# A change to a kernel

A Trainium2 kernel in Tile. Each change is traced through the code before it is run; then its result is given, and at the end why.

## The inputs

From the reference program:

~~~python
D_MODEL = 1024
BATCH = 1
SEQ = 1024
DEPTH = 2
HEAD_DIM = 64
DSW_GROUPS = ((128, 1), (512, 4), (2048, 16))
DSW_HEADS_PER_GROUP = 4
DSW_HEADS = DSW_HEADS_PER_GROUP * len(DSW_GROUPS)
SB_HEADS = D_MODEL // (4 * HEAD_DIM)
W_A = DSW_HEADS * HEAD_DIM
W_B = SB_HEADS * HEAD_DIM
OUT_A = DSW_HEADS_PER_GROUP * HEAD_DIM
OUT_B = W_B
N_IN = 3 * W_A + 3 * W_B + 2 * D_MODEL
BLOCK = 128
D_FF = 2816
CONV_WIDTH = 3
RMS_EPS = 1e-6
kernel_name = "hybrid_dilated_stickbreaking_gated_block"
_drawn_inputs = setup_inputs
def setup_inputs(seed: int = 0) -> dict:
    key = jax.random.key(seed)
    ks = jax.random.split(key, 12)
    f32 = jnp.float32
    x = jax.random.normal(ks[0], (BATCH, SEQ, D_MODEL), f32)
    norm1 = 1.0 + 0.05 * jax.random.normal(ks[1], (DEPTH, D_MODEL), f32)
    w_in = jax.random.normal(ks[2], (DEPTH, D_MODEL, N_IN), f32) * D_MODEL ** -0.5
    b_gate = 0.01 * jax.random.normal(ks[3], (DEPTH, 2 * D_MODEL), f32)
    w_br = jax.random.normal(ks[4], (DEPTH, OUT_A + OUT_B, D_MODEL), f32) * OUT_A ** -0.5
    w_o = jax.random.normal(ks[5], (DEPTH, D_MODEL, D_MODEL), f32) * D_MODEL ** -0.5
    norm2 = 1.0 + 0.05 * jax.random.normal(ks[6], (DEPTH, D_MODEL), f32)
    w_up = jax.random.normal(ks[7], (DEPTH, D_MODEL, 2 * D_FF), f32) * D_MODEL ** -0.5
    conv_w = jax.random.normal(ks[8], (DEPTH, CONV_WIDTH, D_FF), f32) * CONV_WIDTH ** -0.5
    conv_b = 0.01 * jax.random.normal(ks[9], (DEPTH, D_FF), f32)
    w_down = jax.random.normal(ks[10], (DEPTH, D_FF, D_MODEL), f32) * D_FF ** -0.5
    norm_f = 1.0 + 0.05 * jax.random.normal(ks[11], (D_MODEL,), f32)
    return {"x": x, "norm1": norm1, "w_in": w_in, "b_gate": b_gate, "w_br": w_br, "w_o": w_o,
            "norm2": norm2, "w_up": w_up, "conv_w": conv_w, "conv_b": conv_b, "w_down": w_down,
            "norm_f": norm_f}
def setup_inputs(seed=0):
    import zlib
    import numpy as np
    out = dict(_drawn_inputs(seed))
    spreads = {}
    factors = {'b_gate': 25.687, 'conv_b': 7.577}
    for name, (base, spread) in spreads.items():
        noise = np.random.default_rng([zlib.crc32(name.encode()), seed]).standard_normal(out[name].shape)
        drawn = base * np.exp(spread * noise) if base else spread * noise
        out[name] = __import__('jax').numpy.asarray(drawn.astype(out[name].dtype))
    for name, factor in factors.items():
        out[name] = (out[name] * factor).astype(out[name].dtype)
    return out
~~~

## The kernel

This version passes the check below. Parts that the changes do not touch are left out, as marked.

~~~python
import concourse.bass as bass
import concourse.tile as tile
from concourse import mybir
from concourse._compat import with_exitstack
from concourse.masks import make_identity
F32 = mybir.dt.float32
F32R = mybir.dt.float32r
I32 = mybir.dt.int32
BF16 = mybir.dt.bfloat16
AF = mybir.ActivationFunctionType
ALU = mybir.AluOpType
PSUM = bass.MemoryType.PSUM
DRAM = bass.MemoryType.DRAM
P = 128
T = 1024
D = 1024
KD = D // P
HF = 512
# ... lines 19 to 32 left out
GROUPS = (2, 2, 3, 4)
# ... lines 34 to 46 left out
def trunk_kernel(ctx, tc, x, norm1, w_in, b_gate, w_br, w_o, norm2, w_up, conv_w, conv_b, w_down, norm_f, out, depth=None, probe=None):
# ... lines 48 to 52 left out
    sb = ctx.enter_context(tc.tile_pool(name="sb", bufs=1))
# ... lines 54 to 86 left out
    xs = [dr.tile([P, KD, HF], F32, name=f"xs{n}") for n in range(2)]
    gs = dr.tile([KD, 2, P, 2, HF], F32, name="gs")
    gd = dr.tile([NF // 2, 7, P, 2, HF], F32, name="gd")
# ... lines 90 to 94 left out
    def kept_product(key):
        if key not in first_half_product:
            first_half_product[key] = dr.tile([P, HF], F32, name="q1")
# ... lines 98 to 101 left out
        return sb.tile([P, 512], dtype, tag="pt", bufs=PT, name=name)
    def big(name, dtype=F32):
        return sb.tile([P, 2, T], dtype, tag="e8", bufs=6, name=name)
    def quarter(name, dtype=F32, c=HF):
        return sb.tile([P, 2048 // c, c], dtype, tag="xa", bufs=4, name=name)
    def split(hi, lo, src):
        act.copy(hi, src)
        dve.tensor_tensor(lo, src, f32(hi), ALU.subtract)
    def weights(src, cols, place=None):
# ... lines 111 to 113 left out
        for r in range(0, KD, per):
            raw = sb.tile([P, per, cols], F32, tag="wr", bufs=NRAW, name="w_raw")
# ... lines 116 to 121 left out
            split(hi, lo, raw)
            got += [(hi[:, i, :], lo[:, i, :]) for i in range(per)]
        return got
    def product(o, pairs, first=True, last=True, share=False):
        n = len(pairs)
        quantum = 2 * 512 // o.shape[-1]
        for i, ((lh, ll), (rh, rl)) in enumerate(pairs):
            pe.matmul(o, lh, rh, start=(first and i == 0), stop=False, skip_group_check=share)
# ... lines 130 to 133 left out
    def drive(side, main, ratio, lead=0):
        due = 0.0
        for _ in range(lead):
            next(main, 0)
        for _ in side:
            due += ratio
            while due >= 1.0:
                due -= 1.0
                if next(main, 0) == 0:
# ... lines 143 to 145 left out
    def abreast(*gens):
        gens = list(gens)
        while gens:
            for g in list(gens):
                if next(g, 0) == 0:
# ... lines 151 to 153 left out
    def relay(*units, primed=False):
        if not primed:
            next(units[0])
        for i, u in enumerate(units):
            if i + 1 < len(units):
                next(units[i + 1])
            yield from u
    class Dense:
# ... lines 162 to 177 left out
        def ready(self, unit, most=1):
            while most and unit[3] < (READY if unit[2] else 1):
                next(unit[1])
                unit[3] += 1
                most -= 1
        def at(self, ahead, f):
            self.later.setdefault(self.count + ahead, []).append(f)
# ... lines 185 to 187 left out
        def fetch(self):
            def there(i):
                return i < 16 and {"N11", f"1{i // 8}", f"2{i // 8}", "v1", "v2"} <= self.done
            while self.kq < self.scored + 2 and there(self.kq):
                fetch_kq(self.kq)
                self.at(LEAD, lambda i=self.kq: self.done.add(f"F{i}"))
# ... lines 194 to 203 left out
        def step(self):
            while True:
# ... lines 206 to 220 left out
                word = next(self.now[1], 0)
# ... lines 222 to 226 left out
                elif word == "turn" or not self.now[2]:
# ... lines 228 to 255 left out
    def attend(dense, items):
        late = None
        for i, (name, first, rest, rate, make) in enumerate(items):
            if i == 0:
                dense.until(first)
# ... lines 261 to 269 left out
            for m, (t, p) in enumerate(micro):
                seq.append(t)
                if m == 0 and late:
                    seq.append(late)
                if m >= 1:
                    seq.append(micro[m - 1][1])
# ... lines 276 to 286 left out
            if pending or i + 1 == len(items):
                seq.append(late)
                late = None
            gap = max(1.0, len(seq) * 0.7 / max(1, len(nxt)))
            at = 0.0
            for j, f in enumerate(seq):
                if nxt and j >= at:
                    nxt.pop(0)()
                    at += gap
# ... lines 296 to 314 left out
    def new_h(n):
        H[n] = [
            sb.tile([P, KD, HF], F32R, tag=f"hh{n}", name=f"hh{n}"),
            sb.tile([P, KD, HF], F32R, tag=f"hl{n}", name=f"hl{n}"),
        ]
    X = [None, None]
    def new_x(n):
        X[n] = [quarter(f"x{n}") for _ in range(2)]
    def xc(n, e, sub=slice(0, HF)):
# ... lines 324 to 328 left out
    def x_in(n, h):
        if h == 0:
            X[n] = [None, None]
        X[n][h] = quarter(f"x{n}")
        nc.sync.dma_start(X[n][h], xs[n][:, 4 * h : 4 * h + 4, :])
    ACC = [None, None]
    def norm_add(n, e, first=False, sub=slice(0, HF), adds=None):
        if first:
            ACC[n] = sb.tile([P, HF], F32, tag="ql", bufs=2, name="nrm")
        acc = ACC[n]
        acc = acc[:, sub]
        sq = acc if first else small("sq")[:, sub]
        act.activation(sq, xc(n, e, sub), AF.Square)
        if not first:
            (adds or (dve if e % 3 == 1 else pool)).tensor_tensor(acc, acc, sq, ALU.add)
    def gain_in(n, e, sub=slice(0, HF)):
        x = xc(n, e, sub)
        act.mul(x, x, g1[:, 0, e : e + 1])
    def table(func, after):
        junk = sb.tile([P, 1], F32, tag="junk", name="junk")
        act.activation(junk, after, func, bias=eps[:, 0:1], scale=0.0)
    S, B = {}, {}
    def kept_f32(n, e):
        i = e % 4
        if n == 0 or e < 2:
            if e % 2 == 0:
                B[n, e] = sb.tile([P, 2, HF], F32, **(dict(tag="ot") if n else dict(tag="p4", bufs=4)), name="b_f32")
                B[n, e], B[n, e + 1] = B[n, e][:, 0, :], B[n, e][:, 1, :]
        elif e < 7:
            B[n, e] = small("b_f32")
        else:
            B[n, e] = sb.tile([P, HF], F32, tag="bias", name="b_f32")
        return B[n, e]
    def new_s(t):
        hi, lo = big("t_hi", F32R), big("t_lo", F32R)
        S[t] = [tuple(x.rearrange("p a (b c) -> p (a b) c", c=HF)[:, i, :] for x in (hi, lo)) for i in range(4)]
    def first_sum():
        new_s(3)
        for i in range(4):
            s3 = small("s3")
            dve.tensor_tensor(s3, B[0, 4 + i], B[0, i], ALU.subtract)
            split(*S[3][i], s3)
            yield
    def norm(n, gain, tag, then=None, keep=False):
# ... lines 373 to 389 left out
        for e in range(KD):
            hf = kept_f32(n, e) if keep else small("hf")
# ... lines 392 to 394 left out
            (pool if e % 2 and not (keep and n) else dve).tensor_tensor(lo, hf, f32(hi), ALU.subtract)
            if e < KD - 1:
                yield
    R = {}
# ... lines 399 to 405 left out
    def values_part(vt, w, ms):
        for m in ms:
            o = bank("ps", "v_ps")
            for j in range(2):
# ... lines 410 to 413 left out
                for k in range(KD):
                    hh, hl = h_part(n, k)
                    pairs.append(((hh[:, tok], hl[:, tok]), w[k]))
# ... lines 417 to 422 left out
            dve.tensor_tensor(vv[:, :, :, 64:128], ov, f32(vv[:, :, :, 0:64]), ALU.subtract)
            yield
    def keys_half(kt, w, n):
        o = bank("ps", "k_ps")
        yield from product(o, [(w[k], h_part(n, k)) for k in range(KD)])
        ka, kb = (kt[:, i, n * HF : (n + 1) * HF] for i in range(2))
        act.copy(ka[0:64], o[0:64])
        act.copy(kb[64:128], o[64:128])
        dve.tensor_tensor(ka[64:128], o[0:64], f32(ka[0:64]), ALU.subtract)
        dve.tensor_tensor(kb[0:64], o[64:128], f32(kb[64:128]), ALU.subtract)
        yield
    def queries_half(q, w, n, scale):
        qt, ql = q
        o = bank("ps", "q_ps")
        yield from product(o, [(w[k], h_part(n, k)) for k in range(KD)])
        qa, qb, la, lb = (a[:, i, n * HF : (n + 1) * HF] for a in (qt, ql) for i in range(2))
# ... lines 439 to 441 left out
        dve.scalar_tensor_tensor(la[0:64], o[0:64], scale, f32(qa[0:64]), ALU.mult, ALU.subtract)
        dve.scalar_tensor_tensor(lb[64:128], o[64:128], scale, f32(qb[64:128]), ALU.mult, ALU.subtract)
# ... lines 444 to 480 left out
    def parts(src, n, name):
        hi, lo = small(name + "h", F32R), small(name + "l", F32R)
        with tc.high_priority(offset=AHEAD):
            split(hi[:, :n], lo[:, :n], src[:, :n])
# ... lines 485 to 491 left out
    def stick_item(pr, s, qp):
# ... lines 493 to 518 left out
        def turn(kb):
            tp = bank("t", "sb_t")
            todo = blocks(kb)
            for c, (j, a) in enumerate(todo):
                pe.transpose(tp[:, c * P : c * P + P], rows[a][:, (kb + j) * P : (kb + j + 1) * P], ident)
            shared[kb] = parts(tp, len(todo) * P, "sb")
# ... lines 525 to 546 left out
    def near_item(pr, s):
# ... lines 548 to 550 left out
            R["on"] = sb.tile([P, 2, T], F32, tag="xa", bufs=4, name="on")
        q, k, vt, on, st = R["q0", pr], R["k0", pr], R["v0"], R["on"], R["st0", pr]
        slot = 2 * pr + s
        got, shared = {}, {}
        def score(m):
            if m == 0:
                shared["bias"] = sb.tile([P, 512], F32, tag="bias", name="bias0")
                dve.tensor_scalar(shared["bias"][:, 0:256], base0, SLOPES[slot], None, ALU.mult)
# ... lines 559 to 561 left out
            todo = []
            for j in range(2):
# ... lines 564 to 567 left out
                todo.append((b, c, zz))
            for b, c, zz in todo:
                pp = got[b // 4][:, 256 * (b % 4) + c : 256 * (b % 4) + 256]
                nm = st[:, 0, s, b : b + 1]
                dve.tensor_tensor_reduce(pp, zz, shared["bias"][:, c:256], 1.0, 3e38, ALU.add, ALU.min, nm)
# ... lines 573 to 582 left out
        def apply(i, some, n, first, last):
            if first:
# ... lines 585 to 587 left out
            for kb, bs in some:
                c0, nb = (bs[0] - 4 * n) * P, len(bs) * P
                for p in (0, 1):
                    pe.matmul(
# ... lines 592 to 594 left out
                        start=(first and w == 0 and p == 0),
# ... lines 596 to 599 left out
            if last:
                fold(on[64 * s : 64 * s + 64, pr, n * HF : (n + 1) * HF], o)
# ... lines 602 to 613 left out
        ):
            for i, some in enumerate(sets):
                micro.append(
# ... lines 617 to 634 left out
    def far_item(dense, pr, s, r, share):
        i = 8 * pr + 4 * s + r
        slot = 2 * pr + s
        if s == 0 and r == 0:
            R["st1", pr] = sb.tile([P, 2, 2, 2, 4], F32, tag="st1", bufs=2, name="st1")
            R["ot", pr] = None
# ... lines 641 to 644 left out
                bias = share["bias"] = sb.tile([P, 2, 256], F32, tag="bias", name="bias1")
# ... lines 646 to 674 left out
            pe.transpose(tp[:, 2 * P : 3 * P], pt[:, 384 + 256 * g : 512 + 256 * g], ident)
            shared[g] = parts(tp, 384, "p1")
        def apply(g):
            if r % 2 == 0 and g == 0:
                share["o"] = bank("o", "o1")
            o, oc, vt = share["o"], 256 * (r % 2), R["v", i][:, g]
            for p in (0, 1):
                pe.matmul(o[:, oc : oc + 256], vt[:, 0:P], shared[g][p][:, 0:256], start=(r % 2 == 0 and g == 0 and p == 0), stop=False, skip_group_check=True)
            for p in (0, 1):
                pe.matmul(o[:, oc + P : oc + 256], vt[:, P:256], shared[g][p][:, 256:384], start=False, stop=(r % 2 == 1 and g == 1 and p == 1), skip_group_check=True)
            if g == 1:
                dense.applied = i + 1
            if r % 2 == 1 and g == 1:
                if R["ot", pr] is None:
                    R["ot", pr] = sb.tile([P, T], F32, tag="ot", name="ot")
                fold(R["ot", pr][64 * s : 64 * s + 64, 512 * (r // 2) : 512 * (r // 2) + 512], o)
                if s == 1 and r == 3:
                    join(pr)
        return [score], [(lambda g=g: turn(g), lambda g=g: apply(g)) for g in range(2)]
    def near_stats(pr):
        sn = R["sn", pr] = sb.tile([P, 2, 2, 2, 4], F32, tag="sn", bufs=1, name="sn")
        nc.sync.dma_start(sn.rearrange("j a s n r -> j (a s) n r"), tok_view(dn[pr]))
    def factors(pr):
        sn, st = R["sn", pr], R["st1", pr]
        nat, far_ = (t.rearrange("j a s n r -> j a (s n r)") for t in (sn, st))
        w = sb.tile([P, 6, 16], F32, tag="sw", bufs=1, name="sw")
        f = R["f", pr] = sb.tile([P, 2, 2, 2, 4], F32, tag="sf", bufs=1, name="sf")
        ff = f.rearrange("j a s n r -> j a (s n r)")
        dve.tensor_tensor(w[:, 0, :], nat[:, 0, :], far_[:, 0, :], ALU.min)
        dve.tensor_tensor(w[:, 1, :], w[:, 0, :], nat[:, 0, :], ALU.subtract)
        dve.tensor_tensor(w[:, 2, :], w[:, 0, :], far_[:, 0, :], ALU.subtract)
        act.activation(w[:, 1:3, :], w[:, 1:3, :], AF.Exp)
        dve.tensor_tensor(w[:, 3, :], w[:, 1, :], nat[:, 1, :], ALU.mult)
        dve.tensor_tensor(w[:, 4, :], w[:, 2, :], far_[:, 1, :], ALU.mult)
        dve.tensor_tensor(w[:, 3, :], w[:, 3, :], w[:, 4, :], ALU.add)
        dve.reciprocal(w[:, 5, :], w[:, 3, :])
        dve.tensor_tensor(ff[:, 0, :], w[:, 1, :], w[:, 5, :], ALU.mult)
        dve.tensor_tensor(ff[:, 1, :], w[:, 2, :], w[:, 5, :], ALU.mult)
        R["fx", pr] = []
        for a in range(2):
            fx = sb.tile([P, 2, 4, 2, 64], F32, tag="p4", bufs=4, name="fx")
            for s in range(2):
                pool.tensor_copy(fx[:, :, :, s, :], f[:, a, s, :, :].unsqueeze(3).to_broadcast([P, 2, 4, 64]))
            R["fx", pr].append(fx.rearrange("p n r s c -> p n r (s c)"))
    def join(pr):
        fx, on, ot = R["fx", pr], R["on"], R["ot", pr]
        spread = []
        for n in range(2):
            for a in range(2):
                o = bank("to"[n], "j_ps")
                for r in range(4):
                    pe.matmul(o[:, r * P : (r + 1) * P], fx[a][:, n, r, :], ident, start=True, stop=True, skip_group_check=True)
                spread.append(o.rearrange("p (r j) -> p r j", r=4))
        mine = on[:, pr, :].rearrange("p (n j r) -> p n r j", n=2, r=4)
        other = ot.rearrange("p (r n j) -> p n r j", r=4, n=2)
        for n in range(2):
            t = small("jn").rearrange("p (r j) -> p r j", r=4)
            dve.tensor_tensor(t, other[:, n], spread[2 * n + 1], ALU.mult)
            dve.tensor_tensor(mine[:, n], mine[:, n], spread[2 * n], ALU.mult)
            dve.tensor_tensor(mine[:, n], mine[:, n], t, ALU.add)
    def half(n, k):
        return [(H[n][0][:, 4 * k + i, :], H[n][1][:, 4 * k + i, :]) for i in range(4)]
    def piece(src):
        hi = sb.tile([P, 512], F32R, tag="wh", bufs=4, name="w_hi")
        lo = sb.tile([P, 512], F32R, tag="wl", bufs=4, name="w_lo")
        split(hi, lo, src)
        return hi, lo
    def seven(o, w, b, first, last):
        for i, (rh, rl) in enumerate(b):
            c = slice(i * P, (i + 1) * P)
            pe.matmul(o, w[0][:, c], rh, start=(first and i == 0), stop=False, skip_group_check=True)
            pe.matmul(o, w[0][:, c], rl, start=False, stop=False, skip_group_check=True)
            pe.matmul(o, w[1][:, c], rh, start=False, stop=(last and i == 3), skip_group_check=True)
            if i == 1:
# ... lines 749 to 784 stand in the diff
    def zeros():
        none = sb.tile([P, 4, 256], F32, tag="ot", name="none")
        pool.memset(none, 0.0)
        for pr in range(2):
            for g in range(2):
                nc.sync.dma_start(tk[pr][:, :, 6 * g, :].rearrange("r p c -> p r c"), none)
    def pair(dense, l, offs, tiled, put):
        key = offs[0]
        def view(x, n=None):
            return x.rearrange("p (r j) -> p r j", r=4) if tiled else x
        def grid(o):
            return o.rearrange("p (j r) -> p r j", r=4) if tiled else o
        def ahead():
            w = weights(w_in[l][:, offs[0] : offs[0] + P], P)
            yield
            t, f = small("q1s"), small("rf")
            o = bank("ps", "r_ps")
            yield from product(o, [(w[k], h_part(1, k)) for k in range(4)])
            act.copy(view(t), grid(o))
            nc.sync.dma_start(kept_product(key), t)
            yield
            o = bank("ps", "r_ps")
            yield from product(o, [(w[k], h_part(1, k)) for k in range(4, KD)])
            dve.tensor_tensor(view(f), view(t), grid(o), ALU.add)
            put(0, 1, f, False)
            yield
        return (ahead, *pair_rest(dense, l, offs, put, view, grid, kept_product(key)))
    def pair_rest(dense, l, offs, put, view, grid, kept):
        raw = []
        def load():
            raw.append(sb.tile([P, 4, 512], F32, tag="ql", bufs=2, name="in_a"))
            for c in range(2):
                nc.sync.dma_start(
                    raw[0][:, 2 * c : 2 * c + 2, :].rearrange("p a (k n) -> p (a k) n", n=P),
                    w_in[l][:, offs[c] : offs[c] + P].rearrange("(k p) n -> p k n", p=P),
                )
        def run():
            if not raw:
                assert dense.loads.pop(0) is load
# ... lines 824 to 851 stand in the diff
            dve.tensor_tensor(view(u5), view(u1), grid(pc), ALU.add)
            w4 = piece(a22)
            if dense.loads:
                dense.loads.pop(0)()
            dense.last(0)
            yield "turn"
            yield
            yield from seven(pa, w7, S[3], False, True)
            dve.tensor_tensor(view(u5), view(u5), grid(pa), ALU.add)
            put(1, 0, u5, False)
            yield "turn"
            yield
            yield from seven(pc, w3, half(0, 1), False, True)
            dve.tensor_tensor(view(r2), view(r2), grid(pc), ALU.add)
            put(0, 0, r2, False)
            dense.last(1)
            yield "turn"
            yield
            for word in seven(pa, w4, S[4], False, True):
                yield "turn"
                yield
            dve.tensor_tensor(view(u1), view(u1), grid(pa), ALU.add)
            put(1, 1, u1, False)
            yield
        return run, load
    def pair_kq(dense, l, g, pr):
        off = 256 * g + P * pr
        def put(c, n, x, psum):
            hi = small("kq_h", F32R)
            lo = small("kq_l", F32R) if psum else x.bitcast(F32R)
            hv, lv, xv = (t if t is x and psum else t.rearrange("p (r j) -> p r j", r=4) for t in (hi, lo, x))
            if c:
                act.mul(hv, xv, -SCALE)
                dve.scalar_tensor_tensor(lv, xv, -SCALE, f32(hv), ALU.mult, ALU.subtract)
            else:
                act.copy(hv, xv)
                dve.tensor_tensor(lv, xv, f32(hv), ALU.subtract)
            for src, kind in ((hv, 2), (lv, 1)) if c else ((hv, 3), (lv, 4)):
                there = tk[pr][:, :, 6 * (g - 1) + kind, n * P : (n + 1) * P]
                nc.sync.dma_start(there.rearrange("r p j -> p r j"), f32(src))
            if (c, n) == (1, 1):
                dense.done.add(f"{g}{pr}")
        return pair(dense, l, (OFF_KA + off, OFF_QA + off), True, put)
    def pair_v(dense, l, g):
        def turn(c, n, f):
            tp = bank("s", "v_t")
            for r in range(4):
                pe.transpose(tp[:, r * P : (r + 1) * P], f[:, r * P : (r + 1) * P], ident)
            for r in (0, 2):
                tw = tp[:, r * P : (r + 2) * P].rearrange("p (r h c) -> p r h c", r=2, h=2)
                vv = small("vv", F32R).rearrange("p (r h c) -> p r h c", r=2, h=2)
                act.copy(vv[:, :, :, 0:64], tw)
                dve.tensor_tensor(vv[:, :, :, 64:128], tw, f32(vv[:, :, :, 0:64]), ALU.subtract)
                for h in range(2):
                    there = tv[c][h, r : r + 2, :, g - 1, n * P : (n + 1) * P]
                    nc.sync.dma_start(there.rearrange("r p c -> p r c"), f32(vv[:, :, h, :]))
            if (c, n) == (1, 1):
                dense.done.add(f"v{g}")
        def put(c, n, x, psum):
            f = x
            if psum:
                f = small("vf")
                act.copy(f.rearrange("p (r j) -> p r j", r=4), x)
            dense.at(4, lambda: turn(c, n, f))
        off = OFF_VA + 256 * g
        return pair(dense, l, (off, off + P), True, put)
    def pair_gate(dense, l, e):
        def put(c, n, x, psum):
            t = x
            if psum:
                t = small("gt")
                act.copy(t, x)
            nc.sync.dma_start(gs[e, n, :, c, :], t)
        return pair(dense, l, (OFF_G + e * P, OFF_G + D + e * P), False, put)
# ... lines 926 to 929 left out
        yield from product(o, [(w[k], h_part(n, k)) for k in range(KD)])
# ... lines 931 to 933 left out
    def residual_in():
        for n in range(2):
            for c in range(4):
                xr = sb.tile([P, T], F32, tag="ql", bufs=2, name="xr")
                t0 = n * HF + c * P
# ... lines 939 to 945 left out
    def mixer(l, pending):
        R.clear()
# ... lines 948 to 950 left out
        next(vectors)
# ... lines 952 to 962 left out
        dense.loads = [load for _, _, load in order]
        dense.side = [({"B02"}, zeros)] * (l == 0) + block_sums()
        def kq(name, pr, after, off, scale):
            offk, offq = (OFF_KB, OFF_QB) if name == "b" else (OFF_KA, OFF_QA)
            return [
                (None, after, keys(("k" + name, pr), l, offk + off), False),
                (name + str(pr), after, queries(("q" + name, pr), l, offq + off, scale), False),
            ]
        dense.main = [
            *kq("b", 1, set(), P, SCALE),
            ("v0", set(), values("v0", l, OFF_VA), False),
            *kq("0", 0, {"B07s"}, 0, -SCALE),
            *kq("0", 1, {"B17s"}, P, -SCALE),
            (None, {"N11s"}, vs[1][1](), True),
            *((None, {"N11s"}, kqs[g, 0][1](), True) for g in (1, 2)),
            (None, {"N11s"}, vs[2][1](), True),
            *((None, {"N11s"}, kqs[g, 1][1](), True) for g in (1, 2)),
        ]
        items = []
        for pr in range(2):
            for i in range(8):
                needs = ["b1"] if pr else []
                items.append((f"B{pr}{i}", needs, [], RATE[0], lambda pr=pr, i=i: stick_item(pr, i // 4, i % 4)))
        for pr in range(2):
            for s in range(2):
                items.append((f"N{pr}{s}", [f"0{pr}"], ["v0"], RATE[1], lambda pr=pr, s=s: near_item(pr, s)))
        for pr in range(2):
            share = {}
            for i in range(8):
                if i % 4 == 0:
                    share = {}
                items.append((f"T{pr}{i}", [f"F{8 * pr + i}"], [], RATE[2 + pr], lambda pr=pr, i=i, share=share: far_item(dense, pr, i // 4, i % 4, share)))
        attend(dense, items)
        oh = {}
        def branches():
            ob = sb.tile([P, 2, T], F32, tag="xa", bufs=4, name="ob_in")
            nc.sync.dma_start(ob, obd)
            R["ob"] = ob
        def in_two(nm):
            for src in (R["ob" if nm == "b" else "on"],):
                hi, lo = big("oh_" + nm, F32R), big("ol_" + nm, F32R)
                for n in range(2):
                    for c in range(2):
                        sl = slice(n * HF, (n + 1) * HF)
                        split(hi[:, c, sl], lo[:, c, sl], src[:, c, sl])
                oh[nm] = (hi, lo)
        branches()
        todo = [(n, e0 + i) for e0 in range(0, KD, 2) for n in range(2) for i in range(2)]
        gts, wbs, late = {}, [], []
        def gate_in(i):
            if i < len(todo):
                n, e = todo[i]
                gt = gts[i] = sb.tile([P, 2, HF], F32, tag="p4", bufs=4, name="gin")
                nc.sync.dma_start(gt, gs[e, n])
                for ab in range(2):
                    act.activation(gt[:, ab, :], gt[:, ab, :], AF.Sigmoid, bias=bg[:, 0, ab * KD + e : ab * KD + e + 1])
        def branch_in(i):
            if i < len(todo):
                e, wb = todo[i][1], big("br_w", F32R)
                raw = sb.tile([P, 4, 256], F32, tag="wr", bufs=NRAW, name="br_raw")
                nc.sync.dma_start(raw, w_br[l].rearrange("(k p) n -> p k n", p=P)[:, :, e * P : (e + 2) * P])
                parts_ = [[wb[:, h, 512 * q : 512 * q + 512].rearrange("p (k n) -> p k n", k=2) for h in range(2)] for q in range(2)]
                for q in (1, 0):
                    split(*parts_[q], raw[:, 2 * q : 2 * q + 2, :])
                wbs.append(parts_)
        def merged(n, e, m):
            act.copy(H[n][0][:, e, :], m)
            pool.tensor_tensor(H[n][1][:, e, :], m, f32(H[n][0][:, e, :]), ALU.subtract)
        residual = residual_in() if l == 0 else iter(())
        wo = [wo_chunk(l, n, e) for n in range(2) for e in range(KD)]
        for i in range(3):
            gate_in(i)
        dense.hooks = [lambda: in_two("b"), lambda: branch_in(0)]
        dense.finish()
# ... lines 1037 to 1043 stand in the diff
        seen = {}
        for i, ab in order:
            n, e = todo[i]
            sl = slice(n * HF, (n + 1) * HF)
            if i not in seen:
                if e == 0:
                    new_h(n)
                if i % 4 == 0:
                    wb = wbs.pop(0)
                if l and i in X_AT:
                    x_in(X_AT.index(i) // 2, X_AT.index(i) % 2)
            gt = gts[i]
            ec = slice((e % 2) * P, (e % 2 + 1) * P)
            if "ab"[ab] not in oh:
                in_two("a")
            o = bank("st"[ab], "br_ps")
            (wh, wl), (xh, xl) = wb[ab], oh["ab"[ab]]
            for _ in product(o, [((wh[:, c, ec], wl[:, c, ec]), (xh[:, c, sl], xl[:, c, sl])) for c in range(2)]):
                pass
            with tc.high_priority(offset=AHEAD):
                dve.tensor_tensor(gt[:, ab, :], gt[:, ab, :], o, ALU.mult)
            seen[i] = seen.get(i, 0) + 1
            if seen[i] == 1:
                continue
# ... lines 1068 to 1073 stand in the diff
            if i % 4 == 1:
                branch_in(i + 3)
            next(residual, None)
        merged(*late.pop(0))
        for _ in residual:
            pass
        table(AF.Sqrt, gt[:, 1, 0:1])
        S.clear()
        def first_half():
            yield from norm(0, g2[:, 0, :], "t", keep=True)
            yield from first_sum()
        drive(first_half(), relay(*wo, primed=True), 2.5, 36)
        return norm(1, g2[:, 0, :], "t", AF.Gelu, True)
    def ffn(l, pending, final):
        C, due, now = {}, {}, [0, 0]
        def at(ahead, f):
            due.setdefault(now[0] + ahead, []).append(f)
        def new_c(j):
            if j == 1:
                C[j] = [small("cv"), small("cv")]
                return None
            c = sb.tile([P, 2, HF], F32, **(dict(tag="ql", bufs=2) if j == 0 else dict(tag="p4", bufs=4) if j % 2 else dict(tag="ot")), name="cv")
            C[j] = [c[:, 0, :], c[:, 1, :]]
            return c.rearrange("p a b -> p (a b)")
        def taps(j):
            return [cw[:, i, j : j + 1] for i in range(3)], cb[:, 0, j : j + 1]
        def conv(j, u):
            tap, bias = taps(j)
            c = new_c(j)
            act.activation(c, u, AF.Identity, bias=bias, scale=tap[2])
            yield
            dve.scalar_tensor_tensor(c[:, 1:], u[:, 0 : T - 1], tap[1], c[:, 1:], ALU.mult, ALU.add)
            dve.scalar_tensor_tensor(c[:, 2:], u[:, 0 : T - 2], tap[0], c[:, 2:], ALU.mult, ALU.add)
            yield
            act.activation(c, c, AF.Gelu)
            yield
        def conv_half(j, n, o, halo):
            tap, bias = taps(j)
            if n == 0:
                new_c(j)
            c = C[j][n]
            act.activation(c, o, AF.Identity, bias=bias, scale=tap[2])
            dve.scalar_tensor_tensor(c[:, 1:], o[:, 0 : HF - 1], tap[1], c[:, 1:], ALU.mult, ALU.add)
            dve.scalar_tensor_tensor(c[:, 2:], o[:, 0 : HF - 2], tap[0], c[:, 2:], ALU.mult, ALU.add)
            if n == 0:
                dve.tensor_copy(halo, o[:, HF - 2 : HF])
            else:
                dve.scalar_tensor_tensor(c[:, 0:1], halo[:, 1:2], tap[1], c[:, 0:1], ALU.mult, ALU.add)
                dve.scalar_tensor_tensor(c[:, 0:2], halo, tap[0], c[:, 0:2], ALU.mult, ALU.add)
            act.activation(c, c, AF.Gelu)
        def gated(j, n, v):
            c = C[j][n]
            dve.tensor_tensor(c, c, v, ALU.mult)
            later = (2, 3, 4, 5, 7) if j == 1 else (3, 5, 7, 9, 11) if j == NF - 1 else (1, 4, 7, 11, 14)
            def less(dst, a, b):
                return lambda: pool.tensor_tensor(dst, a, b, ALU.subtract)
            if j % 2 == 0:
                c11, c12 = C[j]
                if n == 0:
                    at(3, lambda: spill(j, 0, c11))
                else:
                    at(4, less(c11, c12, c11))
                    at(6, lambda: spill(j, 5, c11))
            elif n == 1:
                s1, c12 = C[j - 1]
                c21 = C[j][0]
                at(1, less(c12, c, c12))
                at(1, less(s1, c, s1))
                at(later[0], lambda: spill(j, 6, c))
                at(later[1], lambda: spill(j, 2, c12))
                at(later[1], less(c, c21, s1))
                at(later[2], lambda: spill(j, 1, s1))
                at(later[3], lambda: spill(j, 4, c21))
                at(later[4], lambda: spill(j, 3, c))
        def spill(j, i, src):
            g = sb.tile([P, 2, HF], F32R, tag="p4", bufs=4, name="g")
            split(g[:, 0, :], g[:, 1, :], src)
            nc.sync.dma_start(gd[j // 2, i], f32(g))
        def chain(units):
            for _ in range(READY):
                next(units[0])
            for i, u in enumerate(units):
                now[1] = i
                then = units[i + 1] if i + 1 < len(units) else iter(())
                next(then, None)
                for word in u:
                    if word == "turn":
                        next(then, None)
# ... lines 1162 to 1167 left out
        def before(steps, n):
            while now[1] < n and next(steps, 0) != 0:
# ... lines 1170 to 1181 left out
        def up_plain(j, order, turns, extra):
# ... lines 1183 to 1188 left out
            for i, parts_ in enumerate(order):
                also = extra.get(i, iter(()))
                for _ in abreast(*(part(j, vv, n, w[vv], halo) for vv, n in parts_)):
                    next(also, None)
# ... lines 1193 to 1197 left out
        def sums():
            new_s(1)
            new_s(2)
            for i in range(4):
                b11, b12, b21, b22 = B[1, i], B[0, i], B[1, 4 + i], B[0, 4 + i]
                dve.tensor_tensor(b11, b12, b11, ALU.subtract)
                split(*S[1][i], b11)
                yield
                dve.tensor_tensor(b12, b22, b11, ALU.subtract)
                split(*S[2][i], b12)
                yield
                dve.tensor_tensor(b22, b21, b12, ALU.subtract)
                yield
        def last_sum():
            S[4] = half(0, 0)
            for i in range(4):
                split(*S[4][i], B[0, 4 + i])
                yield
        def up(j):
# ... lines 1217 to 1221 left out
            a11, a12, a21, a22 = (raw[:, i, :] for i in range(4))
            yield
            u = sb.tile([P, T], F32, tag="wr", bufs=NRAW, name="u")
            u1, u2 = u[:, HF:T], u[:, 0:HF]
            pool.tensor_tensor(u2, a11, a21, ALU.subtract)
            pool.tensor_tensor(a21, a21, a22, ALU.add)
            yield
            w1 = piece(a11)
            yield
            dve.tensor_tensor(a11, a21, a11, ALU.subtract)
            w5 = piece(a21)
            yield
            w6 = piece(a11)
            yield
            pool.tensor_tensor(a11, a12, a11, ALU.subtract)
            yield
            w3 = piece(a11)
# ... lines 1239 to 1242 left out
            w7 = piece(u2)
            yield
            yield from seven(pc, w5, S[1], True, True)
            act.copy(u5, pc)
            w2 = piece(a12)
            yield
            yield from seven(pa, w6, S[2], False, True)
            act.copy(u2, pa)
            w4 = piece(a22)
            yield "turn"
            yield
            yield from seven(pc, w3, half(0, 1), False, True)
            dve.tensor_tensor(u2, u2, pc, ALU.add)
            yield "turn"
            yield
            yield from seven(pa, w7, S[3], False, True)
# ... lines 1259 to 1267 left out
            if j < NF - 1:
                for word in seven(pa, w4, S[4], False, True):
                    next(cv)
                    yield "turn"
                    yield
                next(cv)
                at(3, lambda: next(cv))
                at(4, lambda: (gated(j, 0, u5), gated(j, 1, pa)))
            else:
                for word in seven(pa, w4, S[4], False, True):
                    yield "turn"
                    yield
                for i in (4, 6, 8):
                    at(i, lambda: next(cv))
                at(10, lambda: (gated(j, 0, u5), gated(j, 1, pa)))
            yield
        def down(box):
# ... lines 1285 to 1287 left out
            at = [sum(GROUPS[:g]) for g in range(len(GROUPS))]
            raws, ws, gp, temps, banks = {}, {}, {}, {}, {}
            state = {"g": 0, "w": 0}
            def load_raw(g, i, tag):
                q = at[g] + i
# ... lines 1293 to 1295 left out
            def load_g():
# ... lines 1297 to 1301 left out
                else:
                    t = sb.tile([P, GROUPS[g], 2, HF], F32R, tag=("hh0", "hl0", "hh1", "hl1")[s % 4], name="gd_in")
                gp[s] = []
                for i in range(GROUPS[g]):
                    nc.sync.dma_start(f32(t[:, i]), gd[at[g] + i, k])
                    gp[s].append((t[:, i, 0, :], t[:, i, 1, :]))
            def place(s, g):
                used = [tag for v in range(s, state["w"] + 1) for tag, _ in ws.get(v, ())]
# ... lines 1310 to 1312 left out
            def prep(s, most=3):
                while state["w"] < min(s + most, count):
# ... lines 1315 to 1322 left out
                    for i in range(m):
                        a11, a12, a21, a22 = raws[g, i]
                        if k == 0:
                            temps[i] = small("wd_s")
                            pool.tensor_tensor(temps[i], a11, a21, ALU.subtract)
                            src = a11
                        elif k == 1:
                            pool.tensor_tensor(a21, a21, a22, ALU.add)
                            dve.tensor_tensor(a11, a21, a11, ALU.subtract)
                            src = a11
                        elif k == 6:
                            dve.tensor_tensor(a11, a12, a11, ALU.subtract)
                            src = a11
                        else:
                            src = {2: temps[i], 3: a22, 4: a12, 5: a21}[k]
                        tag = place(s, g)
                        if tag == "p4":
                            w = sb.tile([P, 2, HF], F32R, tag="p4", bufs=4, name="wd")
                            w = (w[:, 0, :], w[:, 1, :])
                            split(*w, src)
                        else:
                            w = piece(src)
                        ws[v].append((tag, w))
                    state["w"] += 1
            def product_of(s, e, sub=slice(0, HF)):
# ... lines 1348 to 1363 left out
            def get(tags):
                return [bank(tags[e // 2], "d_ps") for e in range(4)]
# ... lines 1366 to 1375 left out
            for s, (g, k) in enumerate(flat):
# ... lines 1377 to 1381 left out
                elif s == 7:
                    for i in range(3):
                        load_raw(2, i, "e8")
                elif s == 14:
# ... lines 1386 to 1392 left out
                if k == 0:
                    banks[0] = banks[1] = banks[2] = banks[3] = get(main)
                elif k == 4:
                    banks[4] = get(other)
                elif k == 5:
                    banks[5] = banks[6] = get(main)
                if s == count - 2:
                    prep(s)
                    table(AF.Sqrt, xc(0, 0)[:, 0:1])
                    box.append(final(lambda k, e, sub=slice(0, HF): product_of(count - 7 + k, e, sub)))
# ... lines 1403 to 1418 left out
        units.append(down(box))
        steps = chain(units)
        drive(pending, before(steps, 2), 0.7, 2)
        with tc.manual_schedule(engines=IN_ORDER):
            for _ in before(steps, NF):
                pass
        for _ in steps:
# ... lines 1426 to 1428 left out
    def enter(l):
        def go(rest):
            x_move(0, True)
            heads[l] = [head(l)]
            next(heads[l][0])
# ... lines 1434 to 1442 left out
    def leave(rest):
        ss = sb.tile([P, 8], F32, tag="ss", bufs=2, name="ss")
        fs = sb.tile([P, 8], F32, tag="ss", bufs=2, name="fs")
        ys = [sb.tile([P, 4, D], F32, tag=tag, name="y") for tag in ("hh0", "hl0")]
        def factor(n, cs, tag="t"):
# ... lines 1448 to 1452 left out
            dve.reciprocal(fs[:, a:b], ss[:, a:b])
# ... lines 1454 to 1458 left out
        def out_part(n, c, d2, tp):
            y, d = ys[n][:, c, d2 * HF : (d2 + 1) * HF], slice(d2 * HF, (d2 + 1) * HF)
            f = fs[:, 4 * n + c : 4 * n + c + 1]
# ... lines 1462 to 1465 left out
            t0 = n * HF + c * P
# ... lines 1467 to 1491 left out
        next(last)
        some = [turned(1, 0, d2) for d2 in range(2)]
        next(last)
# ... lines 1495 to 1497 left out
        next(last)
        next(last)
        for d2 in range(2):
            out_part(*turned(1, 1, d2))
        some = [turned(1, c, 1, "t") for c in (2, 3)]
# ... lines 1503 to 1506 left out
    def first():
        gb = sb.tile([P, T], F32, tag="ot", name="gb")
        warm = sb.tile([P, 8], F32, tag="ss", bufs=2, name="warm")
        act.activation(warm[:, 0:1], eps, AF.Sqrt)
        wp = bank("t", "warm")
        for _ in range(WARM):
            pe.matmul(wp[:, 0:P], ident, ident, start=True, stop=True)
        for n in range(2):
            new_h(n)
            for c in range(4):
                t0 = n * HF + c * P
                xr = sb.tile([P, T], F32, tag="p4", bufs=4, name="xr")
                nc.sync.dma_start(xr, xin[t0 : t0 + P, :])
                if n == 0 and c == 0:
                    nc.sync.dma_start(gb, norm1[0].partition_broadcast(P))
                sq = sb.tile([P, T], F32, tag="ql", bufs=2, name="xsq")
                ss = sb.tile([P, 8], F32, tag="ss", bufs=2, name="ss")
                act.activation(sq, xr, AF.Square, accum_out=ss[:, 0:1])
                act.activation(ss[:, 1:2], ss[:, 0:1], AF.Sqrt, bias=eps[:, 0:1], scale=1.0 / D)
                dve.reciprocal(ss[:, 2:3], ss[:, 1:2])
                for e0 in (0, 4):
                    hd = slice(e0 * P, (e0 + 4) * P)
                    dve.scalar_tensor_tensor(xr[:, hd], xr[:, hd], ss[:, 2:3], gb[:, hd], ALU.mult, ALU.mult)
                    tp = bank("s", "x_t")
                    for e in range(4):
                        pe.transpose(tp[:, e * P : (e + 1) * P], xr[:, (e0 + e) * P : (e0 + e + 1) * P], ident)
                    tv = tp.rearrange("p (e t) -> p e t", e=4)
                    hi, lo = (h[:, e0 : e0 + 4, c * P : (c + 1) * P] for h in H[n])
                    split(hi, lo, tv)
                yield
    def setup(l):
        todo = [(g2, norm2[l : l + 1]), (bg, b_gate[l : l + 1]), (cw, conv_w[l]), (cb, conv_b[l : l + 1])]
        todo.append((g1, norm1[l + 1 : l + 2] if l + 1 < depth else norm_f.rearrange("(a d) -> a d", a=1)))
        raw = (sb.tile([P, 2, HF], F32, tag="ot", name="raw_c") if l else big("raw_c")).rearrange("p a (b c) -> p (a b) c", c=P)
        rows = []
        for i, (dst, src) in enumerate(todo):
            rows.append(src.shape[0] * (src.shape[1] // P))
# ... lines 1544 to 1546 left out
        at = [sum(rows[:i]) for i in range(len(rows) + 1)]
        for i, n in enumerate(rows):
            pe.transpose(pt[:, at[i] : at[i + 1]], raw[:n, i, :], ident[:n, :n])
        for i, (dst, src) in enumerate(todo):
            dve.tensor_copy(dst.rearrange("p a c -> p (a c)"), pt[:, at[i] : at[i + 1]])
        yield
    with tc.manual_schedule(engines={mybir.EngineType.PE}):
        pending = first()
        next(pending)
# ... lines 1556 to 1559 left out
def kernel(**inputs):
# ... lines 1561 to 1565 left out
    for name in _INS:
        a = np.ascontiguousarray(inputs[name])
        arrays[f"in_{name}_dram"] = a
        args.append(nc.dram_tensor(f"in_{name}_dram", a.shape, mybir.dt.from_np(a.dtype), kind="ExternalInput").ap())
    args.append(nc.dram_tensor("out_0_dram", (1, T, D), F32, kind="ExternalOutput").ap())
# ... lines 1571 to 1574 left out
~~~

## The check

Each version is built for the chip and then run in the instruction-level simulator with its race detector on. The run must end, and the outputs must be finite and agree with the reference within bounds. A version can fail by a data race, a semaphore race, a deadlock, NaN or inf, wrong values, a read of memory that it has not written, or a refusal by the build. The simulator fills memory that was never written with NaN and refuses most reads of bytes that still belong to an earlier tile. Tile gives a tile its slot at its first write; tiles of one tag take their slots in the order in which the code first writes them, while other ready work may be reordered; a deadlock over slots is found when the kernel is built.

## Change 1, to the kernel above

~~~diff
--- before.py
+++ after.py
@@ -749,36 +749,47 @@
                 yield
     def block_sums():
         keep = {}
+        def at(t, i):
+            if t == 3 and i < 2:
+                if "o" not in keep:
+                    keep["o"] = sb.tile([P, 2, HF], F32, tag="ot", name="h_sum2")
+                return keep["o"][:, i, :]
+            if "r" not in keep:
+                keep["r"] = quarter("h_sum")
+            return keep["r"][:, i, :]
         def first(t, a, b, i):
-            if i == 0:
-                if "r" not in keep:
-                    keep["r"] = quarter("h_sum")
-                new_s(t)
-            r, (ah, al), (bh, bl) = keep["r"][:, i, :], a()[i], b()[i]
+            r, (ah, al), (bh, bl) = at(t, i), a()[i], b()[i]
             pool.tensor_tensor(r, f32(al), f32(bl), ALU.subtract)
             pool.tensor_tensor(r, r, f32(ah), ALU.add)
             pool.tensor_tensor(r, r, f32(bh), ALU.subtract)
         def further(t, a, i):
             if t == 4:
                 S[4] = half(0, 0)
-            elif i == 0:
-                new_s(t)
             r, (ah, al) = keep["r"][:, i, :], a()[i]
             dve.tensor_tensor(r, f32(ah), r, ALU.subtract)
             dve.tensor_tensor(r, r, f32(al), ALU.add)
         def in_two(t, i):
-            split(*S[t][i], keep["r"][:, i, :])
+            if t not in S:
+                new_s(t)
+            split(*S[t][i], at(t, i))
         b11, b12, b21, b22 = (lambda n=n, k=k: half(n, k) for k in range(2) for n in (1, 0))
         todo = []
+        def plan(after, steps):
+            for k in range(max(steps) + 1):
+                todo.append((after, lambda fs=steps.get(k, ()): [g() for g in fs]))
         def series(after, t, f, lag, gap):
-            at = {}
+            steps = {}
             for i in range(4):
-                at.setdefault(i * gap, []).append(lambda i=i: f(i))
-                at.setdefault(i * gap + lag, []).append(lambda i=i: in_two(t, i))
-            for k in range(3 * gap + lag + 1):
-                todo.append((after, lambda fs=at.get(k, ()): [g() for g in fs]))
-        series({"B17"}, 3, lambda i: first(3, b22, b12, i), 6, 5)
-        series({"N01s"}, 1, lambda i: first(1, b12, b11, i), 6, 5)
+                steps.setdefault(i * gap, []).append(lambda i=i: f(i))
+                steps.setdefault(i * gap + lag, []).append(lambda i=i: in_two(t, i))
+            plan(after, steps)
+        def third(i):
+            return lambda: first(3, b22, b12, i)
+        def cast(i):
+            return lambda: in_two(3, i)
+        plan({"B14"}, {0: [third(0)], 6: [third(1)]})
+        plan({"B17"}, {0: [third(2)], 1: [cast(0)], 4: [cast(1)], 6: [third(3)], 9: [cast(2)], 14: [cast(3)]})
+        series({"N01s"}, 1, lambda i: first(1, b12, b11, i), 7, 6)
         series({"N11s"}, 2, lambda i: further(2, b22, i), 1, 1)
         series({"plain", "01", "v0"}, 4, lambda i: further(4, b21, i), 1, 1)
         return todo
@@ -824,28 +835,28 @@
                 load()
             a11, a12, a21, a22 = (raw[0][:, i, :] for i in range(4))
             yield
+            pool.tensor_tensor(a21, a21, a22, ALU.add)
+            yield
+            yield
+            dve.tensor_tensor(a11, a21, a11, ALU.subtract)
+            w6 = piece(a11)
+            yield
+            pool.tensor_tensor(a12, a12, a11, ALU.subtract)
+            pool.tensor_tensor(a11, a22, a11, ALU.subtract)
+            w5 = piece(a21)
+            yield
             u = sb.tile([P, T], F32, tag="wr", bufs=NRAW, name="u")
             u1, u2 = u[:, HF:T], u[:, 0:HF]
             nc.sync.dma_start(u1, kept)
-            pool.tensor_tensor(u2, a11, a21, ALU.subtract)
-            yield
-            pool.tensor_tensor(a21, a21, a22, ALU.add)
-            yield
-            yield
-            dve.tensor_tensor(a11, a21, a11, ALU.subtract)
-            w6 = piece(a11)
-            yield
-            pool.tensor_tensor(a11, a12, a11, ALU.subtract)
-            w5 = piece(a21)
-            yield
-            w7 = piece(u2)
+            yield
+            w7 = piece(a11)
             yield
             u5 = small("u5")
             pa, pc = bank("ps", "i_a"), bank("ps", "i_c")
             yield from seven(pa, w6, S[2], True, True)
             r2 = u2
             dve.tensor_tensor(view(r2), view(u1), grid(pa), ALU.add)
-            w3 = piece(a11)
+            w3 = piece(a12)
             yield "turn"
             yield
             yield from seven(pc, w5, S[1], True, True)
@@ -1037,7 +1048,6 @@
         if l == 0:
             for n in range(2):
                 new_x(n)
-        next(wo[0])
         next(residual, None)
         order = [(i, ab) for ab in (1, 0) for i in range(AHEAD_B)]
         order += [(i, ab) for i in range(AHEAD_B, len(todo)) for ab in range(2)]
@@ -1068,6 +1078,8 @@
             m = small("mrg")
             dve.tensor_tensor(m, gt[:, 0, :], gt[:, 1, :], ALU.add)
             late.append((n, e, m))
+            if i == 11:
+                next(wo[0])
             if len(late) > 1:
                 merged(*late.pop(0))
             gate_in(i + 3)
~~~

### Trace

1. The diff, in order.
 - `block_sums`: new `at(t, i)` sends t=3, i<2 to a [P, 2, HF] tile of tag "ot" (one slot), and everything else to the "xa" quarter.
 - `new_s(t)` moves from `first`/`further` into `in_two`, under `if t not in S`.
 - Sum 3 is now scheduled by two `plan` calls ({"B14"}, {"B17"}). Series 1 changes to lag 7, gap 6.
 - `pair_rest.run`: order and operands of the weight sums change. w7 comes from `a11`, w3 from `a12`, and `u` (tag "wr") is taken later.
 - `mixer`: `next(wo[0])` moves from before the branch loop to i == 11.

2. Values in `run`. Let a11..a22 be the loaded blocks.
 - `a21 = a21 + a22`, then `a11 = a21 - a11` gives s = a21 + a22 - a11, which w6 casts as before.
 - `pool.tensor_tensor(a12, a12, a11, ALU.subtract)` gives a12 - s. The old w3 was the same quantity, stored in a11.
 - `pool.tensor_tensor(a11, a22, a11, ALU.subtract)` gives a22 - s = a11 - a21. The old w7 was a11 - a21, cast from u2. These are equal up to a few fp32 roundings.
 - w5 casts a21, still the sum a21 + a22.

3. Is a block overwritten while another piece still needs it?
 - a12: the later printed lines of `run` use w7, w3 and w4, and only `w4 = piece(a22)` is cast there. No w2 piece exists in this unit, because `ahead` forms that product from weights it loads itself. Nothing reads a12 after w3.
 - a22 is only read by the pool, so w4 sees the loaded data.
 - a11 is read by w6's copy and subtract before the pool rewrites it. That is a write after a read on another engine, and the tile dependency tracking orders it. The two pool instructions go in code order with a tracked dependency on a11, and each is elementwise on its own partitions.

4. Is u2 read before anything writes it, now that the pool write of it is gone?
 - The first use is `r2 = u2`, then `dve.tensor_tensor(view(r2), view(u1), grid(pa), ALU.add)`. `view` only splits the 512 columns, so the whole half is written before the later `view(r2)` read.
 - u1 is filled by the DMA from `kept` before that add, and nothing else in the moved range touches it. The missing write is harmless.

5. Yields in `run` up to the context yield after w7.
 - Old: after load, after the u2 sum, two after the a21 sum, after w6, after w5, after w7: 7.
 - New: after load, two after the a21 sum, after w6, after w5, after the DMA, after w7: 7.
 - `ready` therefore reaches the same place. Pieces of tags "wh"/"wl" are first written in the order w6, w5, w7, w3, w4, as before. `u` is first written later and ends at the same line, so its life in "wr" is shorter.

6. Sum 3 by hand. `third(0)` at B14 step 0 writes o[0]; `third(1)` at step 6 writes o[1].
 - After B17, step 0 writes r[2]. Step 1 has cast 0: S[3] is made and `at(3, 0)` returns o[0]. Step 4 has cast 1 from o[1]. Step 6 writes r[3], step 9 casts r[2], step 14 casts r[3].
 - Each cast follows its sum. b22 and b12 are `half(0, 1)` and `half(0, 0)`, both of H[0], which attention has long been using by B14. The pool operands are SBUF only.
 - Lambdas: `third(i)`, `cast(i)`, and `fs=` defaults bind their values. `at` is the local one in `block_sums`, and no other `at` is shadowed where it is needed.

7. Series 1: f at 0, 6, 12, 18; casts at 7, 13, 19, 25. That is 26 entries against 22.
 - Every r[i] of sum 3 was cast by B17 step 14, before the N01s list starts. Series 2 reads `keep["r"][:, i, :]`, which is sum 1 for all four i and was cast earlier in the list. Series 4 continues from it.
 - Could the four extra steps push S[2] past its first use in `seven(pa, w6, S[2], True, True)`? Two near items lie between N01s and N11s. The rates and the body of `Dense.step` are left out, so this margin cannot be counted.

8. Tag "ot", one slot.
 - At l = 0: gb, then `none` (after B02), then h_sum2 (after B14), then R["ot"] in the T items. `zeros` stands first in `dense.side`, so its DMAs are issued before h_sum2's first write.
 - h_sum2's last read is cast 1 at B17 step 4, and `fold` into R["ot", 0] comes in item T01, after all near items. No later owner has to be written before the earlier owner's last reader, so no cycle arises.
 - At l = 1, raw_c holds "ot" from `setup`. The lines that finish `vectors` are left out; `next(vectors)` opens the mixer.

9. Tag "e8". S[3]'s first write is now at B17 step 1, formerly step 6. The old `new_s` at step 0 took no slot, since a slot is given at the first write. S[1] moves from step 6 to 7; S[2] stays at step 1. The order 3, 1, 2 is unchanged.

10. Is `t not in S` true in the second mixer? The ffn of layer 0 leaves S[3], S[1], S[2] and S[4].
 - The printed `S.clear()` stands at the mixer's end, before `first_half`, which empties the mixer's set for the ffn. The old code made fresh tiles unconditionally; the new one needs an empty dict.
 - If the dict still held entries, `split(*S[3][0], ...)` would write tiles from the ffn. Their six "e8" slots would be held across `load_raw(2, i, "e8")`, and the build would find a deadlock.
 - The end of `ffn` and the three lines after `R.clear()`, where a second clear would stand, are left out. This is the one open point, and it is not closed by a printed line.

11. `next(wo[0])` at i == 11: each i reaches the code past `continue` once, so it runs once, before `relay(*wo, primed=True)`. The last `branch_in` that allocates is at i = 9 (argument 12), so its "wr" tile precedes. The first step of `wo_chunk` formerly ran before `new_h`, so it needs no H, and running it later loses nothing.

12. Weighing. Arithmetic, lifetimes in "ot" and "xa", yields and moved casts all agree. The riskiest new access is the o[0]/o[1] pair in the single "ot" slot, closed by cast 1 at B17 step 4 ahead of `fold` in T01. The remaining danger is a deadlock from a stale S in layer 1, which depends on unprinted lines. The forecast is a pass, with deadlock as the main alternative.

Verdict before the run: it passes the check (chance of passing: 62 in 100).

### Result

The version deadlocked.

~~~text
DeadlockException: Deadlock detected!
Tile wd_raw_10551 (needed by I-10552, InstDMACopy from kernel.py::1306) is waiting for a slot of tag 'e8' of pool 'sb' (bufs=6); all of that tag's slots are held by t_hi_7151, t_hi_7336, t_hi_7338, t_lo_7152, t_lo_7337, t_lo_7339.
Tile bias0_14640 (needed by I-14641, InstTensorScalarPtr from kernel.py::558) is waiting for a slot of tag 'bias' of pool 'sb' (bufs=1); all of that tag's slots are held by bias0_14444.
Tile gd_in_11022 (needed by I-11023, InstDMACopy from kernel.py::1318) is waiting for a slot of tag 'hl1' of pool 'sb' (bufs=1); all of that tag's slots are held by gd_in_10826.
Tile gd_in_11059 (needed by I-11060, InstDMACopy from kernel.py::1318) is waiting for a slot of tag 'hh0' of pool 'sb' (bufs=1); all of that tag's slots are held by gd_in_10877.
Tile gd_in_11096 (needed by I-11097, InstDMACopy from kernel.py::1318) is waiting for a slot of tag 'hl0' of pool 'sb' (bufs=1); all of that tag's slots are held by gd_in_10932.
Tile gd_in_11135 (needed by I-11136, InstDMACopy from kernel.py::1318) is waiting for a slot of tag 'hh1' of pool 'sb' (bufs=1); all of that tag's slots are held by gd_in_10973.
Tile w_raw_12112 (needed by I-12113, InstDMACopy from kernel.py::116) is waiting for a slot of tag 'wr' of pool 'sb' (bufs=2); all of that tag's slots are held by w_raw_12104, w_raw_12108.
If the tiles on a line above must be live at the same time, raise bufs= for their tag or give some of them another tag.
  line 1583, in kernel: with tile.TileContext(nc) as tc:
~~~

## Trying a fix

Step 10 of the trace found this fault: `if t not in S` is false in layer 1. The holders `t_hi_7151`, `t_hi_7336`, `t_hi_7338` and their `t_lo` partners are layer 0's ffn sums, so `wd_raw_10551` finds none of the six `e8` slots free.

~~~diff
--- before.py
+++ after.py
@@ -770,5 +770,5 @@
             dve.tensor_tensor(r, r, f32(al), ALU.add)
         def in_two(t, i):
-            if t not in S:
+            if i == 0 and t != 4:
                 new_s(t)
             split(*S[t][i], at(t, i))
~~~

Cast 0 comes first in every sum, so each mixer makes fresh tiles for sums 3, 1 and 2 at the step where layer 0 already made them, and the ffn's tiles end with the ffn. Sum 4 keeps the `half(0, 0)` that `further` sets. The slot order stays 3, 1, 2. What remains is the four extra entries of series 1 and the later `next(wo[0])`, whose margins rest on left-out lines. A pass is likely. Chance of passing: 80 in 100.

The patched version passed the check.

The run confirms that a fresh `new_s(t)` at cast 0 removes the deadlock, and that the four extra entries of series 1 and the later `next(wo[0])` pass the check; the patched version was not run on a chip. The patch cures the fault and gives up no part of the change: the tiles are still made at the first cast. One origin in the try is loose: `S[3]` comes from `first_sum`, which the mixer drives.

## Why change 1 failed

The deciding rule is Tile's: a tile keeps its slot until its last access, so when all slots of a tag are held, a later request that must be served before the last access of every holder closes a cycle. Layer 1's `split(*S[t][i], at(t, i))` and the `seven` calls that read `S` became such accesses to layer 0's tiles. Before the change, the unconditional `new_s(t)` at `i == 0` replaced each entry first.

On a chip. The build stops while the instructions are being ordered, so no program exists and nothing reaches a chip.

The trace in hindsight. Step 10 reached the cause and then left it as "the one open point", and step 12 forecast a pass. The printed code spoke against a second clear among the omitted lines. The old `first` and `further` called `new_s(t)` for sums 3, 1 and 2 whatever `S` held, so nothing needed an empty `S` at a mixer's start; the diff adds no clear; and the only printed `S.clear()` runs before `first_half`, ahead of the very `new_s(3)`, `new_s(1)` and `new_s(2)` whose entries survive. The removal of an unconditional allocation should have carried the weight.

Step 6's "S[3] is made" and step 9's "The order 3, 1, 2 is unchanged" hold for layer 0 only: in layer 1 of the failing version the guard allocates nothing. Step 12 repeats the error with "moved casts all agree". The counts of step 5 (7 yields each) and step 7 (26 against 22 entries) are right. Step 10's "the one open point" overlooks the margin that step 7 could not count. That margin was not the fault: the patched version keeps lag 7 and gap 6 and passes.

To carry over. When an unconditional tile allocation becomes `if key not in dict`, list every other writer of that dict and every clear, and run the guard for the second layer; a surviving key stretches the old tile's life over all requests for its tag in between.
